# Forward pass of mixer, mLSTM, latent-attention and feed-forward blocks

A Trainium2 kernel in Tile, and a series of changes to it. Each change is traced through the code, then its result is given.

Activations stay with channels on partitions and 512 tokens on the free axis, which `HALVES` splits into two runs of 256. `wload` brings a weight block into `raw` by a DMA on the sync queue; ScalarE copies it to `hi`, VectorE writes the remainder to `lo`, and `mac` issues three TensorE matmuls per product into PSUM tiles of tags `mm` and `sm`, four slots each. `project` loads eight blocks in the first half and uses them again in the second, keeping them in the `wh` and `wl` slots of `s.hp` (5 each) and `s.wp` (3 each); after each half it calls `then`, which, where another stage follows, prepares that half's input to it in `s.xg`. `lead` starts the next stage with several blocks side by side. Tile derives the semaphores from the accesses, and a tile waits at its first write until an earlier tile of its tag has had its last reader.

## The inputs

The reference program's inputs, by name, type and shape:

~~~text
x: float32 [1, 512, 1024]
ffn1_norm: float32 [1024]
ffn1_w_gu: float32 [1024, 5632]
ffn1_w_down: float32 [2816, 1024]
mix_norm: float32 [1024]
w_in: float32 [1024, 5536]
hy_conv_w: float32 [3, 1536]
hy_conv_b: float32 [1536]
hy_ffn_w1: float32 [33, 64]
hy_ffn_b1: float32 [64]
hy_ffn_w2: float32 [64, 64]
hy_ffn_b2: float32 [64]
hy_ffn_w3: float32 [64, 2048]
hy_ffn_b3: float32 [2048]
hy_sin_freq: float32 [64]
hy_decay: float32 [2, 2, 512]
hy_bias_d: float32 [2, 512]
hy_out: float32 [512, 1024]
rw_mu: float32 [2, 1952]
rw_w0: float32 [2, 512]
rw_w2: float32 [2, 64, 512]
rw_a0: float32 [2, 512]
rw_a2: float32 [2, 64, 512]
rw_g2: float32 [160, 512]
rw_k_k: float32 [512]
rw_k_a: float32 [512]
rw_r_k: float32 [8, 64]
rw_ln_w: float32 [512]
rw_ln_b: float32 [512]
rw_out: float32 [512, 1024]
w_out: float32 [1024, 1024]
ffn2_norm: float32 [1024]
ffn2_w_gu: float32 [1024, 5632]
ffn2_w_down: float32 [2816, 1024]
final_norm: float32 [1024]
c_2: float32 [1, 1024]
positions_2: int32 [1, 512]
ada_w_2: float32 [2, 1024, 6144]
ada_b_2: float32 [2, 6144]
norm_g_2: float32 [2, 4, 1024]
a_w_in_2: float32 [1, 1024, 3088]
a_gate_b_2: float32 [1, 2, 8]
a_head_g_2: float32 [1, 8, 128]
a_w_out_2: float32 [1, 1024, 1024]
kv_ada_w_2: float32 [1024, 2048]
kv_ada_b_2: float32 [2048]
kv_norm_g_2: float32 [1024]
kv_w_a_2: float32 [1024, 320]
kv_latent_g_2: float32 [256]
kv_w_b_2: float32 [256, 2048]
b_w_q_a_2: float32 [1, 1024, 384]
b_q_latent_g_2: float32 [1, 384]
b_w_q_b_2: float32 [1, 384, 1536]
b_w_out_2: float32 [1, 1024, 1024]
mlp_w1_2: float32 [2, 1024, 4096]
mlp_w2_2: float32 [2, 4096, 1024]
~~~

## The kernel

This version passes the check below. Parts that the changes do not touch are left out, as marked.

~~~python
import itertools
import math
from contextlib import ExitStack
import numpy as np
import concourse.bacc as bacc
import concourse.bass as bass
import concourse.tile as tile
from concourse import mybir
from concourse.bass_utils import run_bass_kernel_spmd
F32 = mybir.dt.float32
F32R = mybir.dt.float32r
I32 = mybir.dt.int32
AF = mybir.ActivationFunctionType
ALU = mybir.AluOpType
AX = mybir.AxisListType
PSUM = bass.MemoryType.PSUM
DRAM = bass.MemoryType.DRAM
EXP_HALF = math.exp(-0.5)
TWO_PI = 2.0 * math.pi
EVEN_ODD = np.concatenate([np.arange(0, 512, 2), np.arange(1, 512, 2)])
HALVES = (slice(0, 256), slice(256, 512))
_VECS = [
# ... lines 23 to 27 left out
_COL = {}
# ... lines 29 to 32 left out
N_COLS = _n
_CST = [
# ... lines 35 to 37 left out
_CS = {}
# ... lines 39 to 42 left out
N_CST = _n
N_EARLY = _CS["inv"]
def _columns(v):
    v = np.asarray(v).reshape(-1)
    pad = -len(v) % 128
    if pad:
        v = np.concatenate([v, np.zeros(pad, v.dtype)])
    return v.reshape(-1, 128).T
def _pad_cols(w, n):
    return np.concatenate([w, np.zeros(w.shape[:-1] + (n - w.shape[-1],), w.dtype)], axis=-1)
def _blocks(w):
    k, m = w.shape
    return np.ascontiguousarray(w.reshape(k // 128, 128, m // 128, 128).transpose(2, 1, 0, 3))
def _flat(w):
    b = _blocks(w)
    return np.ascontiguousarray(b.transpose(1, 0, 2, 3).reshape(128, -1, 128))
def _wide(w):
    k, m = w.shape
    return np.ascontiguousarray(w.reshape(k // 256, 2, 128, m // 512, 512).transpose(3, 0, 2, 1, 4))
def _constants():
    c = np.zeros((128, N_CST), np.float64)
    def put(name, v):
        v = np.asarray(v)
        c[: v.shape[0], _CS[name]: _CS[name] + v.shape[1]] = v
# ... lines 67 to 78 left out
    put("inv", np.tile((10000.0 ** (-np.arange(32) / 32.0))[:, None], (4, 1)))
# ... lines 80 to 151 left out
class _Pool:
    def __init__(s, K, name, side):
        s.K = K
        s.cm = K.tc.tile_pool(name=name, bufs=1, side=side, reuse_waits="tile")
        s.pool = s.cm.__enter__()
    def t(s, tag, bufs=1, dt=F32, shape=(128, 512)):
        s.K.n += 1
        return s.pool.tile(list(shape), dt, name=f"{tag}{s.K.n}", tag=tag, bufs=bufs)
    def pair(s, tag, bufs=1):
        t = s.t(tag, bufs, F32R, (128, 2, 512))
        return t[:, 0, :], t[:, 1, :]
    def load(s, tag, bufs, src, rows=128):
        t = s.t(tag, bufs)
        s.K.nc.sync.dma_start(t[0:rows, :], src)
        return t
    def close(s):
        s.cm.__exit__(None, None, None)
def _run(steps):
    for _ in steps:
        pass
def _step(side, n):
    for _ in range(n):
        next(side, None)
class _Kernel:
    NRAW, NW, NHOLD, NMM, NSM = 3, 3, 5, 4, 4
    def __init__(s, tc, nc, a, ctx):
        s.tc, s.nc, s.a, s.n = tc, nc, a, 0
        s.cp = ctx.enter_context(tc.tile_pool(name="const", bufs=1))
        s.pp = ctx.enter_context(tc.tile_pool(name="ps", bufs=1, space=PSUM))
        s.dp = ctx.enter_context(tc.tile_pool(name="dr", bufs=1, space=DRAM))
# ... lines 182 to 190 left out
    def mm(s):
        s.n += 1
        return s.pp.tile([128, 512], F32, name=f"mm{s.n}", tag="mm", bufs=s.NMM)
    def sm(s):
        s.n += 1
        return s.pp.tile([128, 512], F32, name=f"sm{s.n}", tag="sm", bufs=s.NSM)
    def const(s, shape, dt=F32):
        s.n += 1
        return s.cp.tile(list(shape), dt, name=f"c{s.n}")
    def dram(s, shape, dt=F32):
        s.n += 1
        return s.dp.tile(list(shape), dt, name=f"d{s.n}")
    def pool(s, name, side="left"):
        return _Pool(s, name, side)
    def col(s, name, k=0):
        o = _COL[name] + k
        return s.cols[:, o:o + 1]
    def cs(s, name, lo=0, hi=None):
        w, o, c = dict(_CST)[name], _CS[name], s.cst
        if o >= N_EARLY:
            o, c = o - N_EARLY, s.cst2
        return c[:, o + lo:o + (w if hi is None else hi)]
    def late(s, X):
        s.cst2 = X.t("cst2", shape=(128, N_CST - N_EARLY))
        s.nc.scalar.dma_start(s.cst2[:, :], s.a["cst"][:, N_EARLY:])
    def wload(s, ap, hold=False):
        nc = s.nc
        k = ap.shape[1]
        raw = s.wp.t("wr", s.NRAW, F32, (128, 8, 128))
        hi, lo = [(s.hp if hold else s.wp).t(n, s.NHOLD if hold else s.NW, F32R, (128, 8, 128)) for n in ("wh", "wl")]
        nc.sync.dma_start(raw[:, 0:k, :], ap)
        nc.scalar.copy(hi[:, 0:k, :], raw[:, 0:k, :])
        nc.vector.tensor_tensor(lo[:, 0:k, :], raw[:, 0:k, :], hi[:, 0:k, :].bitcast(F32), ALU.subtract)
        return hi, lo
    def split(s, src, pair, scale=None):
        nc = s.nc
        hi, lo = pair
        if scale is None:
            nc.scalar.copy(hi, src)
            nc.vector.tensor_tensor(lo, src, hi.bitcast(F32), ALU.subtract)
        else:
            nc.scalar.activation(hi, src, AF.Copy, scale=scale)
            nc.vector.scalar_tensor_tensor(lo, src, scale, hi.bitcast(F32), ALU.mult, ALU.subtract)
        return pair
    def mac(s, ps, w, x, start, stop):
        nc = s.nc
        (whi, wlo), (xhi, xlo) = w, x
        nc.tensor.matmul(ps, whi, xhi, start=start, stop=False)
        nc.tensor.matmul(ps, whi, xlo, start=False, stop=False)
        nc.tensor.matmul(ps, wlo, xhi, start=False, stop=stop)
    def linear(s, ps, ap, xs):
        n = ap.shape[1]
        parts = -(-n // 8)
        step = -(-n // parts)
        ws = [s.wload(ap[:, i:min(i + step, n)]) for i in range(0, n, step)]
        for k in range(n):
            hi, lo = ws[k // step]
            s.mac(ps, (hi[:, k % step, :], lo[:, k % step, :]), xs[k], k == 0, k == n - 1)
    def columns(s, blocks, xs, put):
        for m, ap in enumerate(blocks):
            ps = s.mm()
            s.linear(ps[:, :], ap, xs)
            put(m, slice(0, 512), ps[:, :])
    def weights(s):
        s.n += 1
        s.gp = s.pool(f"xg{s.n}", "right")
        s.xg, s.rg = [s.gp.pair("xg", 8) for _ in range(8)], s.gp.t("rg")
        s.wp = s.pool(f"w{s.n}", "right")
    def unweights(s):
        s.wp.close()
        s.gp.close()
    def hold(s, side="right"):
        s.n += 1
        s.hp = s.pool(f"hold{s.n}", side)
    def unhold(s):
        s.hp.close()
    def project(s, blocks, xs, put, then):
        ws = []
        for ts in HALVES:
            for m, ap in enumerate(blocks):
                if len(ws) == m:
                    ws.append(s.wload(ap, m < s.NHOLD))
                ps, (hi, lo) = s.mm(), ws[m]
                for k in range(len(xs)):
                    s.mac(ps[:, ts], (hi[:, k, :], lo[:, k, :]), [z[:, ts] for z in xs[k]], k == 0, k == len(xs) - 1)
                put(m, ts, ps[:, ts])
            then(ts)
    def lead(s, blocks, xs, hold=True, between=None):
        ws = [s.wload(ap, hold) for ap in blocks]
        ps = [s.mm() if hold and i < s.NMM else s.sm() for i in range(len(blocks))]
        for ts in HALVES:
            for k in range(len(xs)):
                for (hi, lo), p in zip(ws, ps):
                    s.mac(p[:, ts], (hi[:, k, :], lo[:, k, :]), [z[:, ts] for z in xs[k]], k == 0, k == len(xs) - 1)
            if between and ts == HALVES[0]:
                between()
        return ps
    def flat(s, ap):
        n, w = ap.shape[1], None
        for i in range(n):
            if i % 8 == 0:
                w = s.wload(ap[:, i:min(i + 8, n)])
            yield w[0][:, i % 8, :], w[1][:, i % 8, :]
    def wide(s, ap, xs):
        nc = s.nc
        kc = ap.shape[1]
        for n in range(ap.shape[0]):
            ps = [s.mm() for _ in range(4)]
            for i in range(kc):
                whi, wlo = [w.rearrange("p a b -> p (a b)").rearrange("p (k m) -> p k m", k=2) for w in s.wload(
                    ap[n, i].rearrange("p k (a b) -> p (k a) b", a=4))]
                for j in range(2):
                    k = 2 * i + j
                    for t in range(4):
                        ts = slice(128 * t, 128 * t + 128)
                        s.mac(ps[t][:, :], (xs[k][0][:, ts], xs[k][1][:, ts]), (whi[:, j, :], wlo[:, j, :]),
                              k == 0, k == 2 * kc - 1)
            for t in range(4):
                yield n, t, ps[t]
    def rstd(s, P, acc, n, eps=0, ones=None, tag="rs"):
        nc = s.nc
        ps = s.sm()
        nc.tensor.matmul(ps[:, :], s.ones[:, :] if ones is None else ones, acc[:, :], start=True, stop=True)
        r = P.t(tag)
        nc.scalar.activation(r[:, :], ps[:, :], AF.Sqrt, scale=1.0 / n, bias=s.eps[:, eps:eps + 1])
        nc.vector.reciprocal(r[:, :], r[:, :])
        return r
    def sumsq(s, P, acc, src, tag="sq"):
        nc = s.nc
        sq = P.t(tag, 2)
        nc.scalar.activation(sq[:, :], src, AF.Square)
        if acc is not None:
            nc.gpsimd.tensor_tensor(sq[:, :], acc[:, :], sq[:, :], ALU.add)
        return sq
    def squares(s, P, xs, ts, n, out):
        nc, acc = s.nc, [None, None]
        for k, x in enumerate(xs):
            q, eng = k % 2, (nc.vector, nc.gpsimd)[k % 2]
            sq = P.t("sa" if acc[q] is None else "sq", 4, shape=(128, 256))
# ... lines 330 to 336 left out
        acc = [t for t in acc if t is not None]
        for i, t in enumerate(acc):
            nc.tensor.matmul(ps[:, 0:256], s.ones[:, :], t[:, :], start=i == 0, stop=i == len(acc) - 1)
        nc.scalar.activation(out, ps[:, 0:256], AF.Sqrt, scale=1.0 / n, bias=s.eps[:, 0:1])
        nc.vector.reciprocal(out, out)
    def prep(s, P, x, gname):
        def half(ts):
            for k in range(8):
                s.split(x[k][:, ts], [z[:, ts] for z in s.xg[k]], s.col(gname, k))
            _run(s.squares(P, x, ts, 1024, s.rg[:, ts]))
        return half
    def normed(s, P, x, gname):
        nc, rs = s.nc, s.rg
        def half(ts):
            _run(s.squares(P, x, ts, 1024, rs[:, ts]))
            for k in range(8):
                t = P.t("g2", 3, shape=(128, 256))
                nc.vector.scalar_tensor_tensor(t[:, :], x[k][:, ts], s.col(gname, k), rs[:, ts], ALU.mult, ALU.mult)
                s.split(t[:, :], [z[:, ts] for z in s.xg[k]])
        return half
    def shifted(s, P, x, rs, mods, ts):
        nc = s.nc
        for k in range(8):
            t = P.t("g2", 3, shape=(128, 256))
            sc, sh = mods[0][:, k:k + 1], mods[1][:, k:k + 1]
            hi, lo = [z[:, ts] for z in s.xg[k]]
            nc.vector.scalar_tensor_tensor(t[:, :], x[k][:, ts], sc, rs[:, ts], ALU.mult, ALU.mult)
            nc.scalar.activation(hi, t[:, :], AF.Identity, bias=sh)
            nc.vector.scalar_tensor_tensor(lo, t[:, :], sh, hi.bitcast(F32), ALU.add, ALU.subtract)
    def modulated(s, P, x, mods):
        rs = P.t("rs", 2)
        def half(ts):
            _run(s.squares(P, x, ts, 1024, rs[:, ts]))
            s.shifted(P, x, rs, mods, ts)
        return rs, half
    def residual(s, P, x, y, gcol, ts):
        nc = s.nc
        rs = P.t("rs", 2)
        _run(s.squares(P, y, ts, 1024, rs[:, ts]))
        for k in range(8):
            t = P.t("g2", 3, shape=(128, 256))
            nc.vector.scalar_tensor_tensor(t[:, :], y[k][:, ts], gcol[:, k:k + 1], rs[:, ts], ALU.mult, ALU.mult)
            (nc.vector, nc.gpsimd)[k % 3 == 0].tensor_tensor(x[k][:, ts], x[k][:, ts], t[:, :], ALU.add)
    def mlp(s, X, x, l, gcol, follow, beside=None):
        nc, a = s.nc, s.a
        hs = s.xg
        first = s.lead([a["mlp1"][l, f] for f in range(5)], hs)
        s.unhold()
        P = s.pool(f"mlp{l}")
        y = [P.t("y", 8) for _ in range(8)]
        side = iter(beside() if beside else ())
        for q in range(4):
            h = []
            for f in range(8 * q, 8 * q + 8):
                if f < len(first):
                    ps = first[f]
                else:
                    ps = s.sm() if f == len(first) else s.mm()
                    s.linear(ps[:, :], a["mlp1"][l, f], hs)
                t = P.t("r", 3)
                nc.scalar.activation(t[:, :], ps[:, :], AF.Relu)
                nc.gpsimd.tensor_tensor(t[:, :], t[:, :], t[:, :], ALU.mult)
                h.append(s.split(t[:, :], P.pair("h", 8)))
                _step(side, 2 if f > 7 else 0)
            def put(m, ts, ps):
                if q == 0:
                    nc.scalar.copy(y[m][:, ts], ps)
                else:
                    nc.vector.tensor_tensor(y[m][:, ts], y[m][:, ts], ps, ALU.add)
                _step(side, 2)
            w = [a["mlp2"][l, m, :, 8 * q:8 * q + 8] for m in range(8)]
            if q < 3:
                s.columns(w, h, put)
            else:
                for _ in side:
                    pass
                s.hold()
                out, after = follow()
                def then(ts):
                    s.residual(X, x, y, gcol, ts)
                    after(ts)
                s.project(w, h, put, then)
        P.close()
        return out
    def ffn(s, X, x, wgu, wdn, follow, beside=None, rate=2, first=None, groups=(8, 7, 7)):
        nc, xg, rs = s.nc, s.xg, s.rg
        f0, first = 0, first or s.lead([wgu[f, j] for f in range(2) for j in range(2)], xg)
        s.unhold()
        P = s.pool("ffn")
        side = iter(beside() if beside else ())
        for n in groups:
            h = []
            for f in range(f0, f0 + n):
                if 2 * f < len(first):
                    pg, pu = first[2 * f:2 * f + 2]
                else:
                    pg, pu = [s.sm() if 2 * f == len(first) else s.mm() for _ in range(2)]
                    s.linear(pg[:, :], wgu[f, 0], xg)
                    s.linear(pu[:, :], wgu[f, 1], xg)
                t1, t2 = P.t("g", 2), P.t("up", 2)
                nc.vector.tensor_tensor(t1[:, :], pg[:, :], rs[:, :], ALU.mult)
                nc.scalar.activation(t1[:, :], t1[:, :], AF.Silu)
                nc.vector.tensor_tensor(t2[:, :], pu[:, :], rs[:, :], ALU.mult)
                nc.gpsimd.tensor_tensor(t1[:, :], t1[:, :], t2[:, :], ALU.mult)
                h.append(s.split(t1[:, :], P.pair("h", max(groups))))
                _step(side, rate if f > 5 else 0)
            def put(m, ts, ps):
                nc.vector.scalar_tensor_tensor(x[m][:, ts], ps, 0.5, x[m][:, ts], ALU.mult, ALU.add)
                _step(side, rate)
            w = [wdn[m, :, f0:f0 + n] for m in range(8)]
            f0 += n
            if f0 < 22:
                s.columns(w, h, put)
            else:
                for _ in side:
                    pass
                s.hold()
                out, after = follow()
                s.project(w, h, put, after)
        P.close()
        return out
def _reduce(K, ang, n):
    nc = K.nc
    big = 12582912.0
    nc.vector.tensor_scalar(n, ang, 1.0 / TWO_PI, big, ALU.mult, ALU.add)
    nc.vector.tensor_scalar(n, n, big, None, ALU.subtract)
    c1 = 6.28125
    c2 = float((np.array([TWO_PI - c1], np.float32).view(np.uint32) & np.uint32(0xFFFFF000)).view(np.float32)[0])
    c3 = float(np.float32(TWO_PI - c1 - c2))
    for c in (c1, c2, c3):
        nc.vector.scalar_tensor_tensor(ang, n, -c, ang, ALU.mult, ALU.add)
def _sin(K, ang):
    lim = 3.1415925
    K.nc.vector.tensor_scalar(ang, ang, lim, -lim, ALU.min, ALU.max)
    K.nc.scalar.activation(ang, ang, AF.Sin)
def _dft(K, P, j, shape, width=1536):
    raw = P.t("kt", shape=(128, width))[:, 0:1024]
    K.nc.sync.dma_start(raw, K.a["dft"][j])
    pair = [P.t(f"dft{j}", 2, F32R, (128, 1024)) for _ in range(2)]
    K.split(raw, [t[:, :] for t in pair])
    return [t.rearrange("p (k n) -> p k n", k=shape) for t in pair]
def _filters(K, kd):
    nc, a = K.nc, K.a
    P = K.pool("filters", "right")
# ... lines 481 to 500 left out
    for o in range(2):
        for hf in range(2):
# ... lines 503 to 510 left out
            for m in range(4):
# ... lines 512 to 524 left out
                for op in (ALU.add, ALU.subtract):
                    t = P.t("pqr", 2, shape=(128, 256))
                    nc.gpsimd.tensor_tensor(t[:, :], e[:, 0, :], e[:, 1, :], op)
                    pr = P.t("pq", 8, F32R, (128, 2, 256))
                    pq.append(K.split(t[:, :], (pr[:, 0, :], pr[:, 1, :])))
                yield
            yield
# ... lines 532 to 581 left out
    def zpair():
        Q, bufs = next(ring)
        t = Q.t("zt", bufs, F32R, (128, 2, 256))
        return t[:, 0, :], t[:, 1, :]
    def tok(src):
        for tt in range(4):
            ps = K.mm()
            o = 256 * (tt % 2) + tt // 2
            for p in range(2):
                nc.tensor.transpose(ps[:, 128 * p:128 * p + 128], src[p][:, o:o + 255:2], K.cs("ident"))
            yield tt, ps[:, 0:256]
# ... lines 593 to 626 left out
    def values(hf):
        u = D.t("kt", shape=(128, 1024)).rearrange("p (h t) -> p h t", h=2)
        for p in range(2):
            nc.sync.dma_start(u[:, p, :], ud[8 + 2 * hf + p])
        return [u[:, p, :] for p in range(2)]
# ... lines 632 to 668 left out
def _c8(x):
    return x.rearrange("p (c t) -> p c t", c=8)
def _rwkv_in(K, P1, F, first, order, rd, sd):
    nc, a = K.nc, K.a
    c0 = F.t("c0", shape=(128, 16))
# ... lines 674 to 709 left out
    def __init__(s, d):
        s.d = d
        s.order = list(range(8)) if d == 0 else list(range(7, -1, -1))
        s.b1, b2 = (0, 1) if d == 0 else (1, 0)
        s.r1, s.r2 = slice(32 * s.b1, 32 * s.b1 + 32), slice(32 * b2, 32 * b2 + 32)
def _rwkv_front(K, P, F, D, td, ad, rd, kd):
# ... lines 716 to 724 left out
    for p in range(4):
# ... lines 726 to 751 left out
        A, B = P.t("ar", 4, shape=(128, 8, 2, 64)), P.t("bk", 4, shape=(128, 8, 2, 64))
# ... lines 753 to 800 left out
    nc.sync.dma_start(D.td1[:, :, :], T1[rows])
def _rwkv_back(K, P, D, rd, y0):
    nc, a, d, r1, r2 = K.nc, K.a, D.d, D.r1, D.r2
    vts, bts = [], []
# ... lines 805 to 828 left out
            def u8(x):
                return x.rearrange("p (u t) -> p u t", u=8)
# ... lines 831 to 885 left out
    for p in range(4):
        ps = K.sm()
        for n, c in enumerate(D.order):
            for hh in range(2):
                hs = slice(64 * hh, 64 * hh + 64)
                u = 2 * c + hh
                nc.tensor.matmul(ps[hs, 64 * c:64 * c + 64], vts[p][:, u, :], D.gr[p][:, u, :], start=True, stop=n == 0)
                if n:
                    nc.tensor.matmul(ps[hs, 64 * c:64 * c + 64], st[p][n][hs, :], D.ar[p][hs, c, 1, :],
                                     start=False, stop=True)
        y = P.t("t1")
        if d == 0:
            nc.scalar.copy(y[:, :], ps[:, :])
            nc.sync.dma_start(y0[p], y[:, :])
        else:
            nc.sync.dma_start(y[:, :], y0[p])
            nc.vector.tensor_tensor(y[:, :], y[:, :], ps[:, :], ALU.add)
        yield p, y
def _rwkv_tail(K, T, p, y, rd, sd, kd):
    nc, a = K.nc, K.a
    if p == 0:
        T.gate = [T.load(n, 1, z, h) for n, z, h in (
            ("s0", sd[0], 128), ("s1", sd[1, 0:32], 32), ("g0", a["rg2"][0:128], 128), ("g1", a["rg2"][128:160], 32))]
    s0, s1, g0, g1 = T.gate
    kr, v = T.load("krt", 1, kd[p]), T.load("vt", 1, rd[8 + p])
    br = T.t("br", 1, shape=(128, 128))
    nc.gpsimd.tensor_scalar(br[:, :], K.cs("blk"), K.col("rk", p), None, ALU.mult)
    ps = K.sm()
    nc.tensor.matmul(ps[:, :], K.cs("blk"), y[:, :], start=True, stop=True)
    z, sq = T.t("z", 2), T.t("sq")
    nc.vector.scalar_tensor_tensor(z[:, :], ps[:, :], -1.0 / 64, y[:, :], ALU.mult, ALU.add)
    nc.scalar.activation(sq[:, :], z[:, :], AF.Square)
    ps = K.sm()
    nc.tensor.matmul(ps[:, :], br[:, :], kr[:, :], start=True, stop=True)
    nc.vector.tensor_tensor(v[:, :], ps[:, :], v[:, :], ALU.mult)
    ps, r = K.sm(), T.t("rv", 2, shape=(128, 8))
    for j in range(4):
        nc.tensor.matmul(ps[:, 2 * j:2 * j + 2], sq[:, 128 * j:128 * j + 128], K.cs("blk")[:, 0:128:64], start=True, stop=True)
    nc.scalar.activation(r[:, :], ps[:, 0:8], AF.Sqrt, scale=1.0 / 64, bias=K.eps[:, 1:2])
    nc.vector.reciprocal(r[:, :], r[:, :])
    gate = K.sm()
    nc.tensor.matmul(gate[:, :], g0[:, 128 * p:128 * p + 128], s0[:, :], start=True, stop=False)
    nc.tensor.matmul(gate[:, :], g1[0:32, 128 * p:128 * p + 128], s1[0:32, :], start=False, stop=True)
    ps = K.sm()
    for j in range(4):
        for h in range(2):
            nc.tensor.matmul(ps[64 * h:64 * h + 64, 128 * j:128 * j + 128],
                             r[:, 2 * j + h:2 * j + h + 1].to_broadcast([128, 64]), K.cs("ident"), start=True, stop=True)
    nc.vector.tensor_tensor(z[:, :], z[:, :], ps[:, :], ALU.mult)
    nc.scalar.activation(z[:, :], z[:, :], AF.Identity, scale=K.col("lnw", p), bias=K.col("lnb", p))
    nc.gpsimd.tensor_tensor(z[:, :], z[:, :], v[:, :], ALU.add)
    nc.vector.tensor_tensor(z[:, :], z[:, :], gate[:, :], ALU.mult)
    K.split(z[:, :], K.xg[4 + p])
def _mixer(K, xd, kd):
    nc, a = K.nc, K.a
    gd, ud, yh, y0, rd, sd, kr = [K.dram([n, 128, 512]) for n in (16, 12, 4, 4, 20, 2, 4)]
    order = (12, 13, 4, 0, 8, 5, 1, 9, 6, 2, 10, 7, 3, 11, 14, 15)
    first = K.lead([a["w_in"][m] for m in order[:5]], K.xg)
    K.unhold()
    P1, R, F = K.pool("win", "right"), K.pool("rwkv"), K.pool("front")
    low = _rwkv_in(K, P1, F, first, order, rd, sd)
    fwd, bwd = _Dir(0), _Dir(1)
    _rwkv_front(K, R, F, fwd, *low, rd, kr)
    for _ in _rwkv_back(K, R, fwd, rd, y0):
        pass
    _rwkv_front(K, R, F, bwd, *low, rd, kr)
    F.close()
    D = K.pool("dft")
    mats = [_dft(K, D, j, 4, 1024) for j in range(2)]
    _win_rest(K, P1, ud, gd)
    P1.close()
    K.unweights()
    C = K.pool("conv", "right")
    _hyena(K, C, D, mats, ud, kd, yh)
    C.close()
    D.close()
    T = K.pool("tail")
    K.weights()
    M1 = K.pool("merge1", "right")
    for p in range(4):
        K.split(M1.load("g", 8, yh[p])[:, :], K.xg[p])
    def gated(P, j, m, name, bufs):
        g = P.load("g", bufs, gd[8 * j + m])
        ps = K.mm()
        K.linear(ps[:, :], a[name][m], K.xg[4 * j:4 * j + 4])
        nc.vector.tensor_tensor(g[:, :], g[:, :], ps[:, :], ALU.mult)
        return g
    for p, y in _rwkv_back(K, R, bwd, rd, y0):
        _rwkv_tail(K, T, p, y, rd, sd, kr)
    hy = [gated(M1, 0, m, "hy_out", 8) for m in range(8)]
    T.close()
    R.close()
    X = K.pool("x")
    K.hold("left")
    M = K.pool("merge2")
    x = [X.load("x", 8, xd[k]) for k in range(8)]
    merged = []
    for m in range(8):
        g = gated(M, 1, m, "rw_out", 3)
        nc.vector.tensor_tensor(g[:, :], g[:, :], hy[m][:, :], ALU.add)
        merged.append(K.split(g[:, :], K.xg[m] if m < 4 else M.pair("merged", 4)))
    M1.close()
    def put(m, ts, ps):
        nc.vector.tensor_tensor(x[m][:, ts], x[m][:, ts], ps, ALU.add)
    half = K.prep(X, x, "g2")
    K.project([a["w_out"][m] for m in range(8)], merged, put, half)
    M.close()
    return x, X
def _rotary(K, Y, P):
    nc = K.nc
    K.sin, K.cos = Y.t("sin"), Y.t("cos")
    sin, cos, pi = K.sin[:, :], K.cos[:, :], P.t("acc", 4, dt=I32)
    nc.sync.dma_start(pi[:, :], K.a["pos"].to_broadcast([128, 512]))
    nc.vector.tensor_copy(sin, pi[:, :])
    nc.vector.tensor_scalar(sin, sin, K.cs("inv"), None, ALU.mult)
    _reduce(K, sin, P.t("acc", 4)[:, :])
    nc.vector.tensor_scalar(cos, sin, 0.5, None, ALU.mult)
    _sin(K, sin)
    _sin(K, cos)
    nc.scalar.activation(cos, cos, AF.Square)
    nc.vector.tensor_scalar(cos, cos, -2.0, 1.0, ALU.mult, ALU.add)
    nc.vector.tensor_scalar(sin, sin, K.cs("sgn"), None, ALU.mult)
def _ada(K, X, mods, layer, Y=None):
    nc, a = K.nc, K.a
    P = K.pool(f"ada{layer}", "right")
# ... lines 1011 to 1013 left out
    base, groups = (0, 3) if layer == 0 else (12, 4)
    rd = K.dram([4 * groups, 512])
    for g4 in range(groups):
        accs = []
        for j in range(4):
            acc = P.t("acc", 4)
            for k in range(8):
# ... lines 1021 to 1028 left out
                if k % 2:
                    yield
            accs.append(acc)
        ps = K.sm()
        for j in range(4):
            nc.tensor.matmul(ps[32 * j:32 * j + 32, :], K.ones[:, 0:32], accs[j][:, :], start=True, stop=True)
        row = P.t("acc", 4)
        nc.scalar.copy(row[:, :], ps[:, :])
        nc.scalar.dma_start(rd[4 * g4:4 * g4 + 4], row[0:128:32, :])
    n = 16 * groups
    raw = X.t(f"mods{layer}", shape=(128, n))
    nc.sync.dma_start(raw[:, :], rd.rearrange("g (c p) -> p (g c)", p=128))
    b = _COL["adab"] + 48 * layer
    nc.vector.tensor_tensor(raw[:, :], raw[:, :], K.cols[:, b:b + n], ALU.add)
# ... lines 1043 to 1046 left out
    def part(i):
        return raw[:, 8 * i:8 * i + 8]
    def times(x, g, plus):
        t = X.t("modc", 9, shape=(128, 8))
        nc.vector.scalar_tensor_tensor(t[:, :], x, plus, K.cols[:, g:g + 8], ALU.add, ALU.mult)
        return t
    n = _COL["ng"] + 32 * layer
    mods.append((times(part(1), n, 1.0), part(0), times(part(2), n + 8, 0.0),
                 times(part(4), n + 16, 1.0), part(3), times(part(5), n + 24, 0.0)))
    if layer == 1:
        mods.append((times(part(7), _COL["kvg"], 1.0), part(6)))
def _mlstm(K, X, x, gcol, follow):
    nc, a = K.nc, K.a
    hs = K.xg
    first = K.lead([a["aw_g"][0]] + [a["aw_qk"][m] for m in range(4)], hs)
    K.unhold()
    P = K.pool("mlstm")
    ps = first[0]
    ig, lf, e, mn = P.t("mx", 2), P.t("wt", 2), P.t("mx", 2), P.t("wt", 2)
    fs = slice(32, 40)
# ... lines 1067 to 1070 left out
    nc.scalar.activation(e[fs, :], e[fs, :], AF.Ln, bias=1.0)
    nc.vector.tensor_scalar(mn[fs, :], lf[fs, :], 0.0, None, ALU.min)
    nc.vector.tensor_tensor(mn[fs, :], mn[fs, :], e[fs, :], ALU.subtract)
    lft = P.t("lft", shape=(128, 4, 8))
# ... lines 1075 to 1107 left out
    for m in range(8):
        if m < 4:
            ps = first[1 + m]
        else:
            ps = K.mm()
            K.linear(ps[:, :], a["aw_qk"][m], hs)
        t = P.t("qk", 8)
        nc.scalar.activation(t[:, :], ps[:, :], AF.Copy, scale=1.0 if m < 4 else 0.125)
        qk.append(t)
    vt = [P.t("v", 4, shape=(128, 8, 129)) for _ in range(4)]
    for t in range(4):
        nc.gpsimd.memset(vt[t][:, :, 128:129], 1.0)
    for n, t, ps in K.wide(a["aw_v"], hs):
        nc.scalar.copy(vt[t][:, 4 * n:4 * n + 4, 0:128], ps.rearrange("p (h e) -> p h e", h=4))
    og = []
    for m in range(8):
        ps = K.mm()
        K.linear(ps[:, :], a["aw_o"][m], hs)
        t = P.t("og", 8)
        nc.scalar.activation(t[:, :], ps[:, :], AF.Sigmoid)
        og.append(t)
    hn = [P.t("hn", 4, shape=(128, 8, 128)) for _ in range(4)]
    def finish(h0, n, small):
        den, ssq, sc = [small[:, i, 0:n, :] for i in range(3)]
        nc.vector.tensor_tensor(den, den, ent[:, h0:h0 + n, :], ALU.max)
        nc.vector.reciprocal(den, den)
        nc.vector.tensor_tensor(sc, den, den, ALU.mult)
# ... lines 1135 to 1138 left out
        for i in range(n):
            h, ps = h0 + i, K.sm()
            for t in range(4):
                nc.vector.tensor_scalar(hn[t][:, h, :], hn[t][:, h, :], sc[:, i, t:t + 1], None, ALU.mult)
                nc.tensor.transpose(ps[:, 128 * t:128 * t + 128], hn[t][:, h, :], K.cs("ident"))
            t2 = P.t("t2", 2)
            nc.vector.scalar_tensor_tensor(t2[:, :], ps[:, :], K.col("hg", h), og[h][:, :], ALU.mult, ALU.mult)
            K.split(t2[:, :], K.xg[h])
    def scores(h):
        hp = slice(64 * (h % 2), 64 * (h % 2) + 64)
        q, k = qk[h // 2], qk[4 + h // 2]
        pb = K.sm()
        nc.tensor.matmul(pb[:, :], sel[:, h, :], mp[:, :], start=True, stop=True)
        ss = []
        for j in range(4):
            o = 128 * j
            ps = K.mm()
            nc.tensor.matmul(ps[:, o:512], k[hp, o:o + 128], q[hp, o:512], start=True, stop=True)
            wt, st = P.t("wt", 2), P.t(f"ss{j}", 2, shape=(128, 512 - o))
            nc.scalar.activation(wt[:, o:512], pb[:, o:512], AF.Exp, scale=-1.0, bias=gt[:, j, h:h + 1])
            nc.vector.scalar_tensor_tensor(st[:, :], wt[:, o:512], 1.0, ps[:, o:512], ALU.min, ALU.mult)
            nc.gpsimd.tensor_tensor(st[:, 0:128], st[:, 0:128], K.cs("cmask"), ALU.mult)
            ss.append(st)
        return ss
    groups, ss, small = {0: 3, 3: 3, 6: 2}, scores(0), None
    for h in range(8):
        nxt = scores(h + 1) if h < 7 else None
        done = None
        if h in groups:
            done = (h0, groups[h0], small) if h else None
            h0, small = h, P.t("small", 2, shape=(128, 3, 4, 4))
        for t in range(4):
            ps = K.sm()
            for j in range(t + 1):
                nc.tensor.matmul(ps[:, 0:129], ss[j][:, 128 * (t - j):128 * (t - j) + 128], vt[j][:, h, :],
                                 start=j == 0, stop=j == t)
            nc.scalar.copy(hn[t][:, h, :], ps[:, 0:128])
            nc.scalar.activation(small[:, 0, h - h0, t:t + 1], ps[:, 128:129], AF.Abs)
            sq = P.t("sqh", 2, shape=(128, 128))
            nc.scalar.activation(sq[:, :], hn[t][:, h, :], AF.Square, accum_out=small[:, 1, h - h0, t:t + 1])
        ss = nxt
        if done:
            finish(*done)
    finish(h0, groups[h0], small)
    P.close()
    return _out(K, X, x, a["aw_out"], gcol, follow)
def _out(K, X, x, w, gcol, follow):
    P = K.pool("out")
    y = [P.t("y", 8) for _ in range(8)]
    K.hold()
    def put(m, ts, ps):
        K.nc.scalar.copy(y[m][:, ts], ps)
    out, after = follow()
    def then(ts):
        K.residual(X, x, y, gcol, ts)
        after(ts)
    K.project([w[m] for m in range(8)], K.xg, put, then)
    P.close()
    return out
def _mla(K, X, x, rs, mods, gcol, follow):
    nc, a = K.nc, K.a
    kva = K.lead([a["kv_a"][m] for m in (2, 3, 0, 1)], K.xg)
    for ts in HALVES:
        K.shifted(X, x, rs, mods, ts)
    K.unhold()
    P = K.pool("mla")
    def rotate(pa, pb, out):
        t = P.t("pe", 3)
        nc.vector.tensor_tensor(out, pa, K.cos[:, :], ALU.mult)
        nc.vector.tensor_tensor(t[:, :], pb, K.sin[:, :], ALU.mult)
        nc.gpsimd.tensor_tensor(out, out, t[:, :], ALU.add)
    def latent(products, gname, out):
        n, cs, rs = len(products), [], P.t("rl")
        for ps in products:
            t = P.t("lat", 3)
            nc.scalar.copy(t[:, :], ps[:, :])
            cs.append(t)
        stats = [K.squares(X, cs, ts, 128 * n, rs[:, ts]) for ts in HALVES]
        for z in stats:
# ... lines 1218 to 1221 left out
        for m in range(n):
            nc.vector.scalar_tensor_tensor(cs[m][:, :], cs[m][:, :], K.col(gname, m), rs[:, :], ALU.mult, ALU.mult)
            t = P.t("pt", 2, F32R, (128, 1280)) if n == 2 else P.t("latp", 3, F32R, (128, 1024))
            out.append(K.split(cs[m][:, :], (t[:, 0:512], t[:, 512:1024])))
    kr = P.t("kr")
    rotate(kva[0][:, :], kva[1][:, :], kr[:, :])
    ckv, cq = [], []
    steps = latent(kva[2:], "klg", ckv)
    next(steps)
    qa = K.lead([a["q_a"][m] for m in range(3)], K.xg, False, lambda: _run(steps))
    steps = latent(qa, "qlg", cq)
    next(steps)
    kn, w = [], K.flat(a["kv_n"])
    for h in range(8):
        ps = K.mm()
        for k in range(2):
            K.mac(ps[:, :], next(w), ckv[k], k == 0, k == 1)
        t = P.t("kn", 8)
        nc.scalar.copy(t[:, :], ps[:, :])
        kn.append(t)
        if h == 7:
            _run(steps)
# ... lines 1244 to 1247 left out
    for h in range(8):
        ps = K.mm()
        for k in range(3):
            K.mac(ps[:, :], next(w), cq[k], k == 0, k == 2)
        t = P.t("qn", 8)
        nc.scalar.copy(t[:, :], ps[:, :])
        qn.append(t)
    qa, qr = [], []
    for m in range(8):
        ps = K.mm()
        for k in range(3):
            K.mac(ps[:, :], next(w), cq[k], k == 0, k == 2)
        if m < 4:
            t = P.t("qr", 4)
            nc.scalar.copy(t[:, :], ps[:, :])
            qr.append(t)
        else:
            t = qr[m - 4]
            rotate(t[:, :], ps[:, :], t[:, :])
    scale = 192.0 ** -0.5
    def probabilities(h):
# ... lines 1269 to 1271 left out
        for t in range(4):
            n, ts = 128 * t + 128, slice(128 * t, 128 * t + 128)
            ps = K.mm()
            nc.tensor.matmul(ps[:, 0:n], qn[h][:, ts], kn[h][:, 0:n], start=True, stop=False)
            nc.tensor.matmul(ps[:, 0:n], qr[h // 2][hp, ts], kr[hp, 0:n], start=False, stop=True)
            nc.vector.tensor_tensor(ps[:, ts], ps[:, ts], K.cs("cneg"), ALU.add)
            mx, sm = P.t("mxs", 4, shape=(128, 1)), P.t("sum", 4, shape=(128, 1))
# ... lines 1279 to 1305 left out
def _program(tc, nc, a, out):
    with ExitStack() as ctx:
        K = _Kernel(tc, nc, a, ctx)
        mods = []
        K.weights()
        F = K.pool("x1")
# ... lines 1312 to 1330 left out
        def mixer():
            xd, half = K.dram([8, 128, 512]), K.normed(F, x, "gm")
            def after(ts):
                half(ts)
                for k in range(8):
                    nc.sync.dma_start(xd[k, :, ts], x[k][:, ts])
            return xd, after
# ... lines 1338 to 1342 left out
        def layer0():
            rs, half = K.modulated(X, x, mods[0])
            rf = X.t("rs", 2)
            def after(ts):
                _run(K.squares(X, x, ts, 1024, rf[:, ts]))
                for k in range(8):
                    nc.vector.scalar_tensor_tensor(x[k][:, ts], x[k][:, ts], K.col("gf", k), rf[:, ts], ALU.mult, ALU.mult)
                half(ts)
            return rs, after
        def layer1():
            return K.modulated(X, x, mods[2])
        def end():
            def after(ts):
                for k in range(8):
                    nc.sync.dma_start(out[k, :, ts], x[k][:, ts])
            return None, after
        K.ffn(X, x, a["ffn2_gu"], a["ffn2_dn"], layer0, lambda: _ada(K, X, mods, 0))
        _mlstm(K, X, x, mods[0][2], lambda: K.modulated(X, x, mods[0][3:5]))
        Y = K.pool("rotary")
# ... lines 1362 to 1368 left out
def kernel(**inputs):
    a = _arrays(inputs)
    nc = bacc.Bacc("TRN2", target_bir_lowering=False, num_devices=1)
    aps = {k: nc.dram_tensor(k, v.shape, mybir.dt.from_np(v.dtype), kind="ExternalInput").ap() for k, v in a.items()}
    out = nc.dram_tensor("out", (8, 128, 512), F32, kind="ExternalOutput").ap()
    with tile.TileContext(nc) as tc:
        _program(tc, nc, aps, out)
    r = run_bass_kernel_spmd(nc, [a], core_ids=[0])
    y = np.asarray(r.results[0]["out"]).reshape(1024, 512)
    return np.ascontiguousarray(y.T)[None]
~~~

## The check

Each version is built for the chip and then run in the instruction-level simulator with its race detector on. The run must end, and the outputs must be finite and agree with the reference within bounds. A version can fail by a data race (a PSUM bank conflict among them), a semaphore race, a deadlock, NaN or inf, wrong values, a read of memory that it has not written, or a refusal by the build. The simulator fills memory that was never written with NaN and refuses most reads of bytes that still belong to an earlier tile. Tile gives a tile its slot at its first write; tiles of one tag take their slots in the order in which the code first writes them, while other ready work may be reordered; a deadlock over slots is found when the kernel is built.

## Change 1, to the kernel above

~~~diff
--- before.py
+++ after.py
@@ -238,11 +238,11 @@
         nc.tensor.matmul(ps, whi, xhi, start=start, stop=False)
         nc.tensor.matmul(ps, whi, xlo, start=False, stop=False)
         nc.tensor.matmul(ps, wlo, xhi, start=False, stop=stop)
-    def linear(s, ps, ap, xs):
+    def linear(s, ps, ap, xs, hold=False):
         n = ap.shape[1]
         parts = -(-n // 8)
         step = -(-n // parts)
-        ws = [s.wload(ap[:, i:min(i + step, n)]) for i in range(0, n, step)]
+        ws = [s.wload(ap[:, i:min(i + step, n)], hold) for i in range(0, n, step)]
         for k in range(n):
             hi, lo = ws[k // step]
             s.mac(ps, (hi[:, k % step, :], lo[:, k % step, :]), xs[k], k == 0, k == n - 1)
@@ -264,19 +264,24 @@
         s.hp = s.pool(f"hold{s.n}", side)
     def unhold(s):
         s.hp.close()
-    def project(s, blocks, xs, put, then):
+    def project(s, blocks, xs, put, then, early=0):
         ws = []
         for ts in HALVES:
-            for m, ap in enumerate(blocks):
-                if len(ws) == m:
-                    ws.append(s.wload(ap, m < s.NHOLD))
-                ps, (hi, lo) = s.mm(), ws[m]
+            m = 0
+            while m < len(blocks):
+                n = (early or 2) if len(ws) < (early or 2) else 1
+                while len(ws) < m + n:
+                    ws.append(s.wload(blocks[len(ws)], len(ws) >= early if early else len(ws) < s.NHOLD))
+                ps = [s.mm() for _ in range(n)]
                 for k in range(len(xs)):
-                    s.mac(ps[:, ts], (hi[:, k, :], lo[:, k, :]), [z[:, ts] for z in xs[k]], k == 0, k == len(xs) - 1)
-                put(m, ts, ps[:, ts])
+                    for p, (hi, lo) in zip(ps, ws[m:m + n]):
+                        s.mac(p[:, ts], (hi[:, k, :], lo[:, k, :]), [z[:, ts] for z in xs[k]], k == 0, k == len(xs) - 1)
+                for p in ps:
+                    put(m, ts, p[:, ts])
+                    m += 1
             then(ts)
-    def lead(s, blocks, xs, hold=True, between=None):
-        ws = [s.wload(ap, hold) for ap in blocks]
+    def lead(s, blocks, xs, hold=True, between=None, early=0):
+        ws = [s.wload(ap, hold and i >= early) for i, ap in enumerate(blocks)]
         ps = [s.mm() if hold and i < s.NMM else s.sm() for i in range(len(blocks))]
         for ts in HALVES:
             for k in range(len(xs)):
@@ -380,8 +385,7 @@
     def mlp(s, X, x, l, gcol, follow, beside=None):
         nc, a = s.nc, s.a
         hs = s.xg
-        first = s.lead([a["mlp1"][l, f] for f in range(5)], hs)
-        s.unhold()
+        first = s.lead([a["mlp1"][l, f] for f in range(5)], hs, early=s.NW)
         P = s.pool(f"mlp{l}")
         y = [P.t("y", 8) for _ in range(8)]
         side = iter(beside() if beside else ())
@@ -392,7 +396,9 @@
                     ps = first[f]
                 else:
                     ps = s.sm() if f == len(first) else s.mm()
-                    s.linear(ps[:, :], a["mlp1"][l, f], hs)
+                    s.linear(ps[:, :], a["mlp1"][l, f], hs, f < 8)
+                    if f == 7:
+                        s.unhold()
                 t = P.t("r", 3)
                 nc.scalar.activation(t[:, :], ps[:, :], AF.Relu)
                 nc.gpsimd.tensor_tensor(t[:, :], t[:, :], t[:, :], ALU.mult)
@@ -1166,7 +1172,7 @@
         done = None
         if h in groups:
             done = (h0, groups[h0], small) if h else None
-            h0, small = h, P.t("small", 2, shape=(128, 3, 4, 4))
+            h0, small = h, P.t("small", 2, shape=(128, 3, 3, 4))
         for t in range(4):
             ps = K.sm()
             for j in range(t + 1):
@@ -1192,7 +1198,7 @@
     def then(ts):
         K.residual(X, x, y, gcol, ts)
         after(ts)
-    K.project([w[m] for m in range(8)], K.xg, put, then)
+    K.project([w[m] for m in range(8)], K.xg, put, then, K.NW)
     P.close()
     return out
 def _mla(K, X, x, rs, mods, gcol, follow):
~~~

The change groups the first blocks in `project`, gives `project`, `lead` and `linear` a choice of weight pool, keeps the hold pool open in `mlp` until `f == 7`, and shrinks `small`. Two things are to be checked: whether every `wh` and `wl` slot requested from `s.hp` or `s.wp` can be released without waiting on its requester, and whether `small` covers every head index written and read in a group.

In `_out`, `early` is 3: `len(ws) >= early` sends blocks 0–2 to `s.wp` (3 slots) and blocks 3–7 to `s.hp` (5 slots). With `early` 0, `len(ws) < s.NHOLD` gives 5 held and 3 not. Either way the eight blocks fit for both `HALVES`. `mlp` then puts blocks 0–2 in `s.wp`, and 3, 4 and `f` 5–7 in `s.hp`, again 3 and 5. Those wait only on projection matmuls earlier in the code, which read nothing of `mlp`. `s.unhold()` follows the last held load, and `_step(side, 2 if f > 7 else 0)` starts no side work before it; until then the hold pool stands beside the `mlp` pool, as it already does for `q` 3. A group opens at most three `mm` tiles of four, each a full 2 KiB bank, so no `start` clears another open sum's bits.

`groups` is `{0: 3, 3: 3, 6: 2}`, so `h - h0` is at most 2. Every head writes planes 0 and 1 for four `t`; `finish` slices `0:n` and writes `sc` itself. The third `small` reuses the slot that `finish` read during `h` 3. Both places hold.

Verdict: it passes the check.

Result: the version passed the check.

## Change 2, on top of change 1

~~~diff
--- before.py
+++ after.py
@@ -421,7 +421,7 @@
                 def then(ts):
                     s.residual(X, x, y, gcol, ts)
                     after(ts)
-                s.project(w, h, put, then)
+                s.project(w, h, put, then, 2)
         P.close()
         return out
     def ffn(s, X, x, wgu, wdn, follow, beside=None, rate=2, first=None, groups=(8, 7, 7)):
@@ -1172,7 +1172,7 @@
         done = None
         if h in groups:
             done = (h0, groups[h0], small) if h else None
-            h0, small = h, P.t("small", 2, shape=(128, 3, 3, 4))
+            h0, small = h, P.t("small", 2, shape=(128, 3, 4, 4))
         for t in range(4):
             ps = K.sm()
             for j in range(t + 1):
~~~

The change passes `early=2` to the `project` call that ends `mlp`, and restores the third dimension of `small` to four. Two things are to be checked: whether the weights that `project` keeps for both entries of `HALVES` fit the slots of `s.wp` and `s.hp`, and whether the slices of `small` read in `finish` are all written for each group.

`w` holds eight blocks, and `project` loads each once, during the first of `HALVES`. With `early` 2, `len(ws) >= early` sends blocks 0 and 1 to `s.wp` and blocks 2–7 to `s.hp`. That is six `wh` tiles for the five slots of `NHOLD`, while one of the three `s.wp` slots stays unused by the projection.

Block 7's `hi` is first written by `nc.scalar.copy(hi[:, 0:k, :], raw[:, 0:k, :])`, which needs a slot from blocks 2–6. Each of those is read again in the second half, so its slot is held until then. A second-half matmul writes a new `mm` tile, and `mm` tiles are first written in code order, behind block 7's first-half tile. That tile's first write is a matmul reading block 7's `hi`. The copy waits for the slot, the slot for second-half matmuls, those for block 7's first-half matmul, and that for the copy.

`small` is harmless: index 3 of its third dimension is never touched, since groups have 3, 3 and 2 heads and `finish` slices `0:n`. The build deadlocks over `wh`.

Verdict: it deadlocks.

Result: the version deadlocked.

~~~text
DeadlockException: Deadlock detected!
Tile wh3078_18217 (needed by I-18220, InstTensorCopy from kernel.py::222) is waiting for a slot of tag 'wh' of pool 'hold3047' (bufs=5); all of that tag's slots are held by wh3058_18057, wh3062_18089, wh3066_18121, wh3070_18153, wh3074_18185.
Tile wr3165_18691 (needed by I-18694, InstDMACopy from kernel.py::221) is waiting for a slot of tag 'wr' of pool 'w1373' (bufs=3); all of that tag's slots are held by wr3077_18216, wr3159_18679, wr3162_18685.
If the tiles on a line above must be live at the same time, raise bufs= for their tag or give some of them another tag.
  line 1380, in kernel: with tile.TileContext(nc) as tc:
~~~

## Change 3, on top of change 1

~~~diff
--- before.py
+++ after.py
@@ -458,7 +458,7 @@
                     pass
                 s.hold()
                 out, after = follow()
-                s.project(w, h, put, after)
+                s.project(w, h, put, after, 2)
         P.close()
         return out
 def _reduce(K, ang, n):
@@ -1172,7 +1172,7 @@
         done = None
         if h in groups:
             done = (h0, groups[h0], small) if h else None
-            h0, small = h, P.t("small", 2, shape=(128, 3, 3, 4))
+            h0, small = h, P.t("small", 2, shape=(128, 3, 4, 4))
         for t in range(4):
             ps = K.sm()
             for j in range(t + 1):
~~~

The change passes `early=2` to the `project` call that ends `ffn`, and sets the third dimension of `small` back to four. Two things are to be checked: whether `finish` reads only entries of `small` that the head loop has written, and whether all blocks of `w` can stay resident in `s.wp` and `s.hp` until the second entry of `HALVES` has used them.

`groups` in `_mlstm` gives 3, 3 and 2 heads, so `h - h0` runs over 0, 1 and 2. The head loop writes planes 0 and 1 of `small` at those indices for all four `t`, and `finish` takes `small[:, i, 0:n, :]` with the same `n`, writing `sc` before using it. A third dimension of four leaves its last index unread, so this place holds.

With the default `groups`, the last group of `ffn` has seven entries in `h` but eight blocks in `w`. With `early` 2, blocks 0 and 1 go to `s.wp` and blocks 2–7 to `s.hp`: six held `wh` tiles against five slots. Blocks 2–6 fill them, and each is read once more for `HALVES[1]`.

Block 7's `nc.scalar.copy` into `hi` therefore waits for a second-half matmul of a block among 2–6. Every second-half matmul writes an `mm` tile that comes after block 7's first-half `mm` tile in the code, and the tag's tiles are first written in that order. Block 7's tile waits for its `hi`, which waits for the copy. The circle is closed and the build deadlocks.

Verdict: it deadlocks.

Result: the version deadlocked.

~~~text
DeadlockException: Deadlock detected!
Tile wh557_3267 (needed by I-3270, InstTensorCopy from kernel.py::222) is waiting for a slot of tag 'wh' of pool 'hold526' (bufs=5); all of that tag's slots are held by wh537_3122, wh541_3151, wh545_3180, wh549_3209, wh553_3238.
Tile wr615_3634 (needed by I-3637, InstDMACopy from kernel.py::221) is waiting for a slot of tag 'wr' of pool 'w14' (bufs=3); all of that tag's slots are held by wr556_3266, wr609_3622, wr612_3628.
If the tiles on a line above must be live at the same time, raise bufs= for their tag or give some of them another tag.
  line 1380, in kernel: with tile.TileContext(nc) as tc:
~~~

## Change 4, on top of change 1

~~~diff
--- before.py
+++ after.py
@@ -994,7 +994,7 @@
     def put(m, ts, ps):
         nc.vector.tensor_tensor(x[m][:, ts], x[m][:, ts], ps, ALU.add)
     half = K.prep(X, x, "g2")
-    K.project([a["w_out"][m] for m in range(8)], merged, put, half)
+    K.project([a["w_out"][m] for m in range(8)], merged, put, half, 2)
     M.close()
     return x, X
 def _rotary(K, Y, P):
@@ -1172,7 +1172,7 @@
         done = None
         if h in groups:
             done = (h0, groups[h0], small) if h else None
-            h0, small = h, P.t("small", 2, shape=(128, 3, 3, 4))
+            h0, small = h, P.t("small", 2, shape=(128, 3, 4, 4))
         for t in range(4):
             ps = K.sm()
             for j in range(t + 1):
~~~

The change passes `early=2` to the `w_out` projection in `_mixer`, and returns the third dimension of `small` to four. Two things are to be checked: whether the `wh` and `wl` tiles drawn from the left-side hold pool and from `s.wp` have slots enough to last through both halves, and whether `prep` overwrites a half of `K.xg` only after that half's matmuls have read `merged`.

`K.hold("left")` opens a pool with five slots each of `wh` and `wl`, and `s.wp` has three. The `w_out` projection has eight blocks. With `early` 2, blocks 0 and 1 use `s.wp`, so blocks 2–7 ask the hold pool for six `wh` slots. Blocks 2–6 take all five and keep them, because `project` reads `ws[m:m + n]` again in the second half.

The first write of block 7's `hi`, `nc.scalar.copy(hi[:, 0:k, :], raw[:, 0:k, :])`, thus waits for a second-half matmul. That matmul's `mm` tile stands behind block 7's first-half `mm` tile, since tiles of one tag are first written in code order. Block 7's tile is first written by a matmul that reads the missing `hi`. Each waits on the next, and the stalled copy also pins one of three `wr` slots.

`prep` is in order: `half(ts)` runs after that half's matmuls in the code, writes only `z[:, ts]` of `K.xg`, and leaves the other half's columns of `merged` intact. The third dimension of `small` only gains an unused index. The deadlock over `wh` decides.

Verdict: it deadlocks.

Result: the version deadlocked.

~~~text
DeadlockException: Deadlock detected!
Tile wh1700_9896 (needed by I-9899, InstTensorCopy from kernel.py::222) is waiting for a slot of tag 'wh' of pool 'hold1618' (bufs=5); all of that tag's slots are held by wh1680_9736, wh1684_9768, wh1688_9800, wh1692_9832, wh1696_9864.
Tile wr1736_10236 (needed by I-10239, InstDMACopy from kernel.py::221) is waiting for a slot of tag 'wr' of pool 'w1373' (bufs=3); all of that tag's slots are held by wr1699_9895, wr1730_10224, wr1733_10230.
Tile ada1878_11243 (needed by I-11244, InstDMACopy from kernel.py::1029) is waiting for a slot of tag 'ada' of pool 'ada0' (bufs=3); all of that tag's slots are held by ada1871_11199, ada1872_11203, ada1877_11239.
If the tiles on a line above must be live at the same time, raise bufs= for their tag or give some of them another tag.
[cut]
~~~
